# A change to a kernel

A Trainium2 kernel in raw Bass. Each change is traced through the code before it is run; then its result is given, and at the end why.

## The inputs

From the reference program:

~~~python
D_MODEL = 1024
BATCH = 1
SEQ = 1024
DEPTH = 2
DEC_BATCH = 1
DEC_SEQ = 64
PAST_LEN = 2048
CHUNK = 64
N_EVEN = (DEPTH + 1) // 2
N_ODD = DEPTH // 2
EPS = 1e-6
A_HEADS = 16
A_KV_HEADS = 4
A_HEAD_DIM = 64
A_GROUP = A_HEADS // A_KV_HEADS
A_WIDTH = A_HEADS * A_HEAD_DIM
WINDOW = 128
WIN_CHUNKS = -(-WINDOW // CHUNK)
WIN_ROWS = WIN_CHUNKS * CHUNK
B_HEADS = 4
B_DK = 128
B_DV = 256
B_WIDTH = B_HEADS * B_DV
B_LOWRANK = 16
B_GATE_NORM = 16.0
C_WIDTH = 1536
C_BLOCKS = 8
C_BLOCK = C_WIDTH // C_BLOCKS
CONV_W = 4
LRU_C = 8.0
MIX_EVEN = A_WIDTH + B_WIDTH
SPLIT_EVEN = (A_WIDTH, A_KV_HEADS * A_HEAD_DIM, A_KV_HEADS * A_HEAD_DIM,
              B_HEADS * B_DK, B_HEADS * B_DK, B_WIDTH, B_LOWRANK, MIX_EVEN)
IN_EVEN = sum(SPLIT_EVEN)
IN_ODD = 2 * C_WIDTH
kernel_name = "hybrid_swa_gla_rglru_stream_step"
~~~

The reference program's inputs, by name, type and shape:

~~~text
x_prompt: float32 [1, 1024, 1024]
x_sample: float32 [1, 64, 1024]
cache_swa_k: float32 [1, 1, 128, 4, 64]
cache_swa_v: float32 [1, 1, 128, 4, 64]
state_gla: float32 [1, 1, 4, 128, 256]
cache_conv: float32 [1, 1, 3, 1536]
state_lru: float32 [1, 1, 1536]
norm_even: float32 [1, 1024]
w_in_even: float32 [1, 1024, 5648]
w_gate_lr: float32 [1, 16, 512]
b_gate_lr: float32 [1, 512]
sinks: float32 [1, 16]
gla_norm: float32 [1, 256]
w_out_even: float32 [1, 2048, 1024]
norm_odd: float32 [1, 1024]
w_in_odd: float32 [1, 1024, 3072]
conv_w: float32 [1, 4, 1536]
conv_b: float32 [1, 1536]
w_rg_a: float32 [1, 8, 192, 192]
b_rg_a: float32 [1, 1536]
w_rg_i: float32 [1, 8, 192, 192]
b_rg_i: float32 [1, 1536]
lru_lambda: float32 [1, 1536]
w_out_odd: float32 [1, 1536, 1024]
norm_final: float32 [1024]
~~~

## The kernel

This version passes the check below. Parts that the changes do not touch are left out, as marked.

~~~python
from contextlib import ExitStack
import numpy as np
import concourse.bass as bass
from concourse import mybir
F32 = mybir.dt.float32
F32R = mybir.dt.float32r
ALU = mybir.AluOpType
ACT = mybir.ActivationFunctionType
AX = mybir.AxisListType
P = 128
DM = 1024
SEQ, DEC = 1024, 64
LIVE = SEQ + DEC
NCH = 3
CW = 364
TOK = NCH * CW
KD = DM // P
EPS = 1e-6
CHUNK = 64
NCK = LIVE // CHUNK
A_HEADS, A_KV, A_DIM = 16, 4, 64
WIN = 128
# ... lines 23 to 27 left out
MIX = 16
OFF_Q, OFF_K, OFF_V, OFF_BQ, OFF_BK, OFF_BV, OFF_LR, OFF_G = 0, 1024, 1280, 1536, 2048, 2560, 3584, 3600
PIECE = 1024
PC_LR, PC_K, PC_V = 0, 1, 3
PC_A, A_PCS = 5, 4
PC_B0 = PC_A + A_KV * A_PCS
# ... lines 34 to 39 left out
USE_A = (2, 1)
USE_A1 = (USE_A[0] + 2, USE_A[1] + 2)
USE_B0 = USE_A1[0] + 4 * (A_KV - 1)
USE_B = (USE_B0 + 3, USE_A1[1])
# ... lines 44 to 49 left out
VC_SINK = 30
VC_C = 46
VB = 12
VC_ALL = VC_C + KC * VB
CC_ID, CC_CAUSAL, CC_DIST = 0, 128, 256
# ... lines 55 to 70 stand in the diff
    return 3 + 3 * m + n
def tile_rows(t):
    return DEC if t == NT - 1 else P
def build_program(nc, xT, weights, vecs_d, consts_d, wlr_d, kc_d, vc_d, sg_d,
                  yT, k_out, v_out, gla_p_out, gla_s_out, conv_out, lru_out):
    k_all = nc.dram_tensor("k_scratch", (A_KV, A_DIM, SEQ + WIN + DEC), F32).ap()
    x1_d = nc.dram_tensor("x1_scratch", (KD, P, TOK), F32).ap()
    ctx = ExitStack()
    with ctx:
        at_byte = [32 * -(-nc.sbuf_base // 32)]
        def sb(name, shape, dt=F32, at=None):
            size = 4 * int(np.prod(shape[1:]))
            if at is None:
                at = at_byte[0]
                at_byte[0] += 32 * -(-size // 32)
            return nc.alloc_sbuf_tensor_at(name, shape, dt, offset=at)
        def sem(name):
            return ctx.enter_context(nc.semaphore(name))
        H = sb("H", [P, MIX, TOK], F32R)
        y_at = at_byte[0]
        Y = sb("Y", [P, MIX, TOK])
        Yr = sb("Yr", [P, MIX, TOK], F32R, at=y_at)
        raw = sb("raw", [P, 2, PIECE])
        w_hi = sb("w_hi", [P, 2, PIECE], F32R)
        w_lo = sb("w_lo", [P, 2, PIECE], F32R)
        vecs = sb("vecs", [P, VC_ALL])
        consts = sb("consts", [P, CC_ALL])
# ... lines 98 to 106 stand in the diff
        cur_n = sb("cur_n", [P, 3, 4])
        lamt = sb("lamt", [P, KC])
        cvo = sb("cvo", [P, KC, 2 * EXT])
        lro = sb("lro", [P, KC, 2])
        arena_at = at_byte[0]
        arena = sb("arena", [P, ARENA])
        ur = sb("ur", [P, 2, 3, TOK], F32R, at=arena_at)
        def part(at, *shape):
            n = int(np.prod(shape))
            assert at + n <= ARENA
            v = arena[:, at:at + n]
            if len(shape) == 2:
                return v.rearrange("p (a b) -> p a b", a=shape[0])
            if len(shape) == 3:
                return v.rearrange("p (a b c) -> p a b c", a=shape[0], b=shape[1])
            return v
        X = part(0, KD, TOK)
        sq = part(KD * TOK, TOK)
        res = part(9 * TOK, 2, TOK)
        acc = part(ARENA - 2 * TOK, TOK)
        rb = part(ARENA - TOK, TOK)
        diag = part(9 * TOK, NT, P)
# ... lines 129 to 143 stand in the diff
        kg = part(3 * TOK, TOK)
        kd = part(4 * TOK, TOK)
        sq2 = part(2 * TOK, 2, TOK)
        gs = part(5 * TOK, 2, TOK)
        tb = part(7 * TOK, 2, TOK)
        Vb = part(7 * TOK, NT, 256)
        o0 = 7 * TOK + NT * 256
        kdT = part(o0, 2, P)
        aT = part(o0 + 512, 2, P)
        St = part(o0 + 768, 3, 256)
        Sst = part(o0 + 1536, 256)
        qs, ks = gs[:, 0, :], gs[:, 1, :]
        elast = part(o0 + 1792, NCK)
        qf = part(o0 + 1792 + NCK, NCK)
        kf = part(o0 + 1792 + 2 * NCK, NCK)
        etile = part(o0 + 1792 + 3 * NCK, NT)
        assert o0 + 1792 + 3 * NCK + NT <= ARENA - 2 * TOK
        xc = part(6 * TOK, 1104)
        tr, ti, aa, th, sa = (part(6 * TOK + 1104 + n * TOK, TOK) for n in range(5))
        gc = th
        U = Y[:, 12:15, :]
        cgz = Y[:, 15, :]
        ps = ctx.enter_context(nc.psum_tensor("ps", [P, 8, 512], F32))
        sets = [ps[:, 0:3, :], ps[:, 3:6, :]]
        def chunks(ap):
# ... lines 169 to 174 stand in the diff
        w_in = [sem("w_in0"), sem("w_in1")]
        x_in = [sem(f"x_in{b}") for b in range(KD)]
        vecs_in, consts_in, wlr_in, vcache_in = sem("vecs_in"), sem("consts_in"), sem("wlr_in"), sem("vcache_in")
        k_all_in, kz_in, gstate_in = sem("k_all_in"), sem("kz_in"), sem("gstate_in")
        res_in = [sem("res_in0"), sem("res_in1")]
        x1_saved, k_saved, v_saved, gla_saved = sem("x1_saved"), sem("k_saved"), sem("v_saved"), sem("gla_saved")
        small_saved, y_saved = sem("small_saved"), sem("y_saved")
        ones_set, w_hi_done, w_split = sem("ones_set"), sem("w_hi_done"), sem("w_split")
        half_done, piece_done = sem("half_done"), sem("piece_done")
        drained = [sem("drained0"), sem("drained1")]
        acc_zero, sq_done, acc_done, ssq_done = sem("acc_zero"), sem("sq_done"), sem("acc_done"), sem("ssq_done")
        ms_done, std_done, rt_done, diag_done = sem("ms_done"), sem("std_done"), sem("rt_done"), sem("diag_done")
# ... lines 187 to 197 stand in the diff
            "bias_ready", "lora_done", "z_act", "z_sub", "gc_done"))
        q_ready, k0_ready, q0_ready, ks_done, e_done, kd_done, s0_ready, b_gate = (sem(n) for n in (
            "q_ready", "k0_ready", "q0_ready", "ks_done", "e_done", "kd_done", "s0_ready", "b_gate"))
        el_done, y_zeroed = sem("el_done"), sem("y_zeroed")
        at_done, kdt_done, at_masked, kdT_done = (sem(n) for n in (
            "at_done", "kdt_done", "at_masked", "kdT_done"))
        tf_set, f_done = sem("tf_set"), sem("f_done")
        gds_done, s_upd, go_done, go_saved = sem("gds_done"), sem("s_upd"), sem("go_done"), sem("go_saved")
        sq2_done, sq2_added, gn_done, gn_std, gn_rstd, gs_done, bn_done, b_done = (sem(n) for n in (
            "sq2_done", "sq2_added", "gn_done", "gn_std", "gn_rstd", "gs_done", "bn_done", "b_done"))
        y_hi_done, y_lo_done = sem("y_hi_done"), sem("y_lo_done")
        lam_act, nsp_ready, cur_ready, xc_zeroed = (sem(n) for n in (
            "lam_act", "nsp_ready", "cur_ready", "xc_zeroed"))
        cv_step, cv_done, u_hi_done, u_lo_done, cvo_done = (sem(n) for n in (
            "cv_step", "cv_done", "u_hi_done", "u_lo_done", "cvo_done"))
        c_tanh, c_a, c_w, c_sqrt, c_iu, c_b, c_scan, c_gy, c_y = (sem(n) for n in (
# ... lines 214 to 216 left out
        def _(sp):
# ... lines 218 to 225 left out
        def _(pool):
# ... lines 227 to 247 left out
        def _(pe):
            def project(s, kts, piece, rhs_hi, rhs_lo, st, first=True, last=True, at0=0, ready=None, half_end=3):
                for n, k in enumerate(kts):
# ... lines 251 to 255 left out
                    for m, (lw, rx) in enumerate(((w_hi, rhs_hi), (w_lo, rhs_hi), (w_hi, rhs_lo))):
                        for c in range(NCH):
                            mm = pe.matmul(sets[st][:, c, 0:CW], lw[:, s, w], rx[:, k, c * CW:(c + 1) * CW],
# ... lines 259 to 263 left out
            H_hi, H_lo = H[:, 0:KD, :], H[:, KD:2 * KD, :]
# ... lines 265 to 268 left out
            def sum_squares(n):
                pe.wait_ge(acc_done, KD * (n + 1))
                for t in range(NT):
                    m = TOK - SEQ if t == NT - 1 else P
                    mm = pe.matmul(ps[0:m, 7, t:t + 1], acc[:, t * P:t * P + m], ones[:, 0:1], start=True, stop=True)
                mm.then_inc(ssq_done, 1)
            def broadcast(n, bank):
# ... lines 276 to 279 left out
                mm = pe.matmul(ps[:, bank, CW:CW + TOK - SEQ], ones, diag[:, NT - 1, 0:TOK - SEQ],
                               start=True, stop=True)
                mm.then_inc(bc_done, 1)
            def project_v(piece, base, between=None):
                for t in range(NT):
# ... lines 285 to 289 left out
                    for k in K8:
                        if t == 0 and k % 2 == 0:
                            pe.wait_ge(w_split, 2 * piece + (k // 2 + 1))
                        wk = slice((k % 4) * 256, (k % 4) * 256 + 256)
                        s = 1 - k // 4
                        for n, (lx, rw) in enumerate(((H_hi, w_hi), (H_hi, w_lo), (H_lo, w_hi))):
                            mm = pe.matmul(ps[0:m, 6 + t % 2, 0:256], lx[:, k, t * P:t * P + m], rw[:, s, wk],
                                           start=(k == 0 and n == 0), stop=(k == KD - 1 and n == 2))
                        if t == NT - 1 and k % 2:
# ... lines 299 to 306 stand in the diff
                             ready=(h_lo_done, 0))
                if k == KD - 1:
                    mm.then_inc(piece_done, 1)
            for k in range(3):
                low_rank_input(k)
            for k in K8:
                if k + 3 < KD:
                    low_rank_input(k + 3)
                b = project(1, [k], PC_K, H_hi, H_lo, 1, first=(k == 0), last=(k == KD - 1), at0=k)
            b.then_inc(piece_done, 1)
            pe.wait_ge(drained[0], 1)
            for k in K8:
# ... lines 319 to 322 left out
                a = project(0, [k], PC_K + 1, H_hi, H_lo, 0, first=(k == 0), last=(k == KD - 1), at0=k)
            a.then_inc(piece_done, 1)
            pe.wait_ge(rb_done, 1)
            project_v(PC_V, 0)
            for n in range(A_PCS):
# ... lines 328 to 367 stand in the diff
                pe.wait_ge(drained[0], before)
                for c in range(NCH):
# ... lines 370 to 413 stand in the diff
                project_v(piece, NT * (i + 1), None if last else lambda: low_rank(i + 1, u0))
                pe.wait_ge(q_ready, i + 1)
                if not last:
                    pe.wait_ge(drained[0], u0 + 1)
                pe.wait_ge(v_free, NT * (i + 2))
                T0 = NT * i
                def front(t):
                    r = tile_rows(t)
# ... lines 422 to 424 left out
                    cols = slice(t * P, t * P + r)
                    mm = pe.matmul(ps[0:r, t % 2, 0:r], kg[:, cols], qg[:, cols], start=True, stop=True)
                    if r == P:
                        mm = pe.matmul(ps[0:CHUNK, t % 2, CHUNK:P], kd[:, t * P:t * P + CHUNK],
                                       qg[:, t * P + CHUNK:(t + 1) * P], start=True, stop=True)
                    mm.then_inc(at_done, 1)
                    pe.transpose(ps[0:r, 2 + 3 * (t % 2), 0:P], ks[:, cols], ident).then_inc(kdt_done, 1)
                def back(t):
# ... lines 433 to 445 left out
                    for e in range(2):
# ... lines 447 to 452 left out
                        mm = pe.matmul(ps[:, 3 + t % 2, e * P:e * P + r], state, qs[:, t * P:t * P + r],
# ... lines 454 to 468 left out
                for c in range(NCH):
                    mm = pe.matmul(sets[1][:, c, 0:CW], ones, sq2[:, 0, c * CW:(c + 1) * CW], start=True, stop=True)
# ... lines 471 to 501 left out
            def out_tile(s, kt, half, k, piece, ready):
                row = half * kt + k
                mm = project(1 - s, [row], piece, H, Yr, s, first=(row == 0), last=(row == 2 * kt - 1), at0=k,
# ... lines 505 to 509 left out
            def odd_group(i, p, first=False):
# ... lines 511 to 513 left out
                for n in range(3):
                    if first and n < 2:
                        for k in K8:
# ... lines 517 to 520 left out
                            mm = project(1 - n, [k], piece + n, H_hi, H_lo, n, first=(k == 0), last=(k == KD - 1),
# ... lines 522 to 526 left out
                for m in range(3):
                    kts = ((0, 1), (0, 1, 2), (1, 2))[m]
                    for n in range(2):
# ... lines 530 to 533 left out
                        project((p + 2 * m) % 2, kts, piece + 3 + 2 * m, U_hi, U_lo, v % 2, at0=4 * n,
                                half_end=None).then_inc(piece_done if n else half_done, 1)
# ... lines 536 to 541 left out
            with pe.Fori(1, 2) as i:
# ... lines 543 to 548 left out
        def _(act):
            act.wait_ge(ones_set, 1)
            act.activation(lamt[:, 0:1], ones[:, 0:1], ACT.Square)
            act.dma_start(vecs[:, :], vecs_d).then_inc(vecs_in, 16)
# ... lines 553 to 559 stand in the diff
            def norm_roots(n):
                act.wait_ge(ms_done, n + 1)
                act.activation(rT[:, 0:NT - 1], rT[:, 0:NT - 1], ACT.Sqrt)
                act.activation(rT[0:TOK - SEQ, NT - 1:NT], rT[0:TOK - SEQ, NT - 1:NT], ACT.Sqrt).then_inc(std_done, 1)
            def norm_copy(n, bank):
                act.wait_ge(bc_done, n + 1)
                act.activation(rb[:, 0:SEQ].rearrange("p (a n) -> p a n", a=2), ps[:, 6:8, :], ACT.Copy)
                act.activation(rb[:, SEQ:TOK], ps[:, bank, CW:CW + TOK - SEQ], ACT.Copy).then_inc(rb_done, 1)
            act.wait_ge(vecs_in, 16)
            for b in range(KD):
                act.wait_ge(x_in[b], 16)
                split_h(0, b)
                if b:
                    act.wait_ge(acc_done, b)
                act.activation(sq, X[:, b, :], ACT.Square).then_inc(sq_done, 1)
            act.dma_start(k_all[:, :, SEQ:SEQ + WIN], kc_d).then_inc(k_all_in, 16)
            act.dma_start(V[:, 8, :], vc_d).then_inc(vcache_in, 16)
            act.wait_ge(piece_done, PC_LR + 1)
            act.activation(chunks(blr_raw), setv(0), ACT.Copy).then_inc(drained[0], 1)
            norm_roots(0)
            norm_copy(0, 5)
            for b in range(2):
                act.wait_ge(drained[1 - b], b + 1)
                for dst, c0, c1, d0, done in ((k_all, 0, SEQ, 0, k_all_in), (k_all, SEQ, LIVE, SEQ + WIN, k_all_in),
                                              (k_out, SEQ - WIN, LIVE, 0, k_saved)):
                    act.dma_start(dst[2 * b:2 * b + 2, :, d0:d0 + c1 - c0].rearrange("g d n -> (g d) n"),
# ... lines 586 to 595 stand in the diff
                if t < NT - 1:
                    act.wait_ge(v_done, t + 1)
                else:
                    act.wait_ge(piece_done, PC_V + 2)
                act.activation(V[0:r, t if t < 8 else 9, :], ps[0:r, 6 + t % 2, 0:256], ACT.Copy,
                               scale=rT[0:r, t:t + 1]).then_inc(v_free, 1)
            act.wait_ge(v_free, NT)
            act.dma_start(v_out[0:P, :], V[:, 7, :]).then_inc(v_saved, 16)
            act.dma_start(v_out[P:P + DEC, :], V[0:DEC, 9, :]).then_inc(v_saved, 16)
            def gate_tanh_of(st, use):
                act.wait_ge(drained[st], use)
                act.activation(gt, gz, ACT.Tanh, scale=0.5).then_inc(gate_tanh, 1)
            for n in range(2):
                gate_tanh_of(n, USE_A[n] + 1)
            def gate_bias(h):
                act.activation(cur_b[:, 0:1], vecs[:, bass.ds(VC_BLR + h, 1)], ACT.Copy).then_inc(bias_ready, 1)
            def log_gate(h, steps=range(3)):
                if 0 in steps:
                    act.wait_ge(lora_done, h + 1)
                    act.dma_start(wlr_cur[:, :], one(wlr_d, h + 1)).then_inc(wlr_in, 16)
                    act.activation(chunks(E), setv(0), ACT.Abs, bias=cur_b[:, 0:1]).then_inc(z_act, 1)
                if 1 in steps:
                    act.wait_ge(z_act, 3 * h + 1)
                    act.activation(E, E, ACT.Exp, scale=-1.0).then_inc(z_act, 1)
                if 2 in steps:
                    act.wait_ge(z_act, 3 * h + 2)
# ... lines 622 to 666 stand in the diff
                act.wait_ge(gc_done, h + 1)
# ... lines 668 to 675 stand in the diff
                if t < NT - 1:
                    act.wait_ge(v_done, (NT - 1) * (i + 1) + t + 1)
                else:
                    act.wait_ge(piece_done, PC_B + B_PCS * i + 2)
                act.activation(Vb[0:r, t, :], ps[0:r, 6 + t % 2, 0:256], ACT.Copy, scale=rT[0:r, t:t + 1])\
# ... lines 681 to 684 left out
            def head(i, last):
                piece = PC_B + B_PCS * i
                act.dma_start(Sst, one(sg_d, i)).then_inc(gstate_in, 16)
# ... lines 688 to 820 left out
            for b in range(KD):
                act.wait_ge(xn_done, b + 1)
                act.dma_start(yT[b], X[:, b, :]).then_inc(y_saved, 16)
            act.wait_ge(y_saved, 16 * KD)
            act.wait_ge(small_saved, 32)
            act.wait_ge(gla_saved, 32 * B_HEADS)
            act.wait_ge(k_saved, 32)
# ... lines 828 to 835 stand in the diff
                dve.wait_ge(h_hi_done, KD * n + b + 1)
                dve.scalar_tensor_tensor(H[:, KD + b, :], X[:, b, :], vecs[:, VC_N[n] + b:VC_N[n] + b + 1],
                                         H[:, b, :].bitcast(F32), ALU.mult, ALU.subtract).then_inc(h_lo_done, 1)
            def norm_factors(n):
                dve.wait_ge(ssq_done, n + 1)
                parts = [(slice(0, P), slice(0, NT - 1)), (slice(0, TOK - SEQ), slice(NT - 1, NT))]
                for r, c in parts:
                    mm = dve.tensor_scalar(rT[r, c], ps[r, 7, c], 1.0 / DM, EPS, ALU.mult, ALU.add)
                mm.then_inc(ms_done, 1)
                dve.wait_ge(std_done, n + 1)
                for r, c in parts:
                    mm = dve.reciprocal(rT[r, c], rT[r, c])
                mm.then_inc(rt_done, 1)
                dve.wait_ge(rt_done, n + 1)
                dve.tensor_tensor(diag, ident.rearrange("p (a n) -> p a n", a=1).to_broadcast([P, NT, P]),
                                  rT[:, :].rearrange("p (a n) -> p a n", n=1).to_broadcast([P, NT, P]),
# ... lines 852 to 856 left out
            for b in range(KD):
                split_h(0, b)
                if b:
                    dve.wait_ge(acc_done, b)
                dve.wait_ge(sq_done, b + 1)
                dve.tensor_tensor(acc, acc, sq, ALU.add).then_inc(acc_done, 1)
# ... lines 863 to 874 stand in the diff
            dve.tensor_tensor(chunks(kT[:, 0, :]), setv(1), chunks(rb), ALU.mult).then_inc(drained[1], 1)
            dve.wait_ge(piece_done, PC_K + 2)
            dve.tensor_tensor(chunks(kT[:, 1, :]), setv(0), chunks(rb), ALU.mult).then_inc(drained[0], 1)
            dve.tensor_tensor(blrT, blr_raw, rb, ALU.mult).then_inc(blr_ready, 1)
            def gate_in(st, piece, before):
                dve.wait_ge(piece_done, piece + 1)
                if before is not None:
                    dve.wait_ge(gated, before)
                dve.tensor_tensor(chunks(gz), setv(st), chunks(rb), ALU.mult).then_inc(drained[st], 1)
# ... lines 884 to 974 stand in the diff
            dve.memset(kf, 1.0).then_inc(tf_set, 1)
            dve.wait_ge(tf_set, 2)
            def log_gate(h, use):
                dve.wait_ge(z_act, 3 * h + 1)
                dve.tensor_scalar(chunks(Ei), setv(0), cur_b[:, 0:1], 0.0, ALU.add, ALU.min).then_inc(drained[0], 1)
                dve.wait_ge(z_act, 3 * h + 3)
                dve.wait_ge(drained[0], use)
                dve.tensor_tensor(Ei, Ei, E, ALU.subtract).then_inc(z_sub, 1)
                dve.wait_ge(z_sub, h + 1)
                for c in range(0, TOK, CHUNK):
                    e = min(c + CHUNK, TOK)
                    last = dve.tensor_tensor_scan(E[:, c:e], ones[:, 0:e - c], Ei[:, c:e], 0.0, ALU.mult, ALU.add)
                last.then_inc(gc_done, 1)
# ... lines 988 to 1019 left out
            def head(i, last):
# ... lines 1021 to 1058 left out
                def gate_in(n):
                    dve.wait_ge(piece_done, piece + 3 + n)
                    dve.tensor_tensor(chunks(gs[:, n, :]), setv(1 - n), chunks(rb), ALU.mult)\
                       .then_inc(drained[1 - n], 1)
                def gate(n):
                    dve.wait_ge(b_gate, 2 * i + n + 1)
                    dve.scalar_tensor_tensor(gs[:, n, :], tb[:, n, :], 1.0, gs[:, n, :], ALU.add, ALU.mult)\
                       .then_inc(gs_done, 1)
# ... lines 1067 to 1073 left out
                def scale():
# ... lines 1075 to 1174 left out
            def group(g, last):
# ... lines 1176 to 1182 left out
                for n in range(3):
                    st = n % 2
# ... lines 1185 to 1268 left out
        kt = w.shape[0] // P
# ... lines 1270 to 1313 left out
    vecs = np.zeros((P, VC_ALL), dt)
# ... lines 1315 to 1326 left out
    consts = np.zeros((P, CC_ALL), np.float32)
# ... lines 1328 to 1363 left out
~~~

## The check

Each version is built for the chip and then run in the instruction-level simulator with its race detector on. The run must end, and the outputs must be finite and agree with the reference within bounds. A version can fail by a data race, a semaphore race, a deadlock, NaN or inf, wrong values, a read of memory that it has not written, or a refusal by the build. The simulator fills memory that was never written with NaN and refuses most reads of bytes that still belong to an earlier tile.

## Change 1, to the kernel above

~~~diff
--- before.py
+++ after.py
@@ -55,16 +55,14 @@
 CC_SLOPE = CC_DIST + 2 * P
 CC_ALL = CC_SLOPE + A_HEADS
 NT = 9
-ATT_UNITS = 2 * NT
-K0_STEPS = 8
-LR_STEP = 2 * K0_STEPS + 1
+UNITS = 4 * NT
+HEADS = 4
+SLOTS = 2 * NT
 ARENA = 14400
 def one(t, k):
     return t[bass.ds(k, 1)].rearrange("a p n -> p (a n)")
 def slot(t, k, a=0, b=None):
     return t[:, bass.ds(k, 1), a:t.shape[2] if b is None else b].rearrange("p a n -> p (a n)")
-def unit(u):
-    return u % NT, u // NT
 def key_cols(t):
     return (P, 2 * P) if t == 0 else (0, WIN + DEC) if t == NT - 1 else (0, 2 * P)
 def c_use(m, n):
@@ -98,9 +96,8 @@
         ones = sb("ones", [P, P])[:, :]
         wlr_cur = sb("wlr_cur", [P, P])
         rT = sb("rT", [P, NT])
-        sm = sb("sm", [P, 3, 12])
+        sm = sb("sm", [P, 3, 5, HEADS])
         nsink = sb("nsink", [P, A_HEADS])
-        cur_sink = sb("cur_sink", [P, 3, 4])
         cur_b = sb("cur_b", [P, 4])
         cur = sb("cur", [P, 3, VB])
         nsp = sb("nsp", [P, KC, 4])
@@ -129,15 +126,16 @@
         blr_raw = part(9 * TOK + NT * P, TOK)
         blrT = part(ARENA - 2 * TOK, TOK)
         KW = SEQ + WIN + DEC
-        q = part(0, 2, TOK)
+        q_at = part(0, 2, TOK)
         kz = part(2184, 2, KW)
-        Vz = part(4616, 10, 192)
-        Ssb = part(6536, 3, 2, 256)
-        PT = part(8072, 2, 512)
+        Ssb = part(4616, 3, HEADS, 2 * P)
+        PT = part(7688, 2, 2, 4 * P)
+        bt = part(9736, 2, HEADS, 2 * P)
         V = Y[:, 8:11, :].rearrange("p a n -> p (a n)")[:, 0:2560].rearrange("p (a n) -> p a n", a=10)
         gt = Y[:, 12, :]
         gz = Y[:, 13, :]
         kT = Y[:, 14:16, :]
+        q_of = [kT, q_at, kT, q_at]
         E = part(0, TOK)
         Ei = part(TOK, TOK)
         qg = part(2 * TOK, TOK)
@@ -169,6 +167,8 @@
             return ap.rearrange("p (c n) -> p c n", c=NCH)
         def setv(s):
             return sets[s][:, :, 0:CW]
+        def by_head(ap):
+            return ap.rearrange("p (h n) -> p h n", n=P)
         ident = consts[:, CC_ID:CC_ID + P]
         causal = consts[:, CC_CAUSAL:CC_CAUSAL + P]
         dist = consts[:, CC_DIST:CC_DIST + 2 * P]
@@ -187,11 +187,10 @@
         bc_done, rb_done, rt_init, xn_done = sem("bc_done"), sem("rb_done"), sem("rt_init"), sem("xn_done")
         h_hi_done, h_lo_done = sem("h_hi_done"), sem("h_lo_done")
         v_done, v_free = sem("v_done"), sem("v_free")
-        a_zeroed, vz_ready, gate_tanh = sem("a_zeroed"), sem("vz_ready"), sem("gate_tanh")
+        bt_ready, gate_tanh = sem("bt_ready"), sem("gate_tanh")
         gated, blr_ready, es_done = sem("gated"), sem("blr_ready"), sem("es_done")
-        sink_neg, sink_cur = sem("sink_neg"), sem("sink_cur")
-        s_done, s_free, mx_done, nm_done, ds_done = (sem(n) for n in (
-            "s_done", "s_free", "mx_done", "nm_done", "ds_done"))
+        sink_neg = sem("sink_neg")
+        s_done, nm_done, ds_done = (sem(n) for n in ("s_done", "nm_done", "ds_done"))
         exp_done, den_done, rcp_done, p_done = sem("exp_done"), sem("den_done"), sem("rcp_done"), sem("p_done")
         pt_done, pt_free, o_done, o_free = sem("pt_done"), sem("pt_free"), sem("o_done"), sem("o_free")
         bias_ready, lora_done, z_act, z_sub, gc_done = (sem(n) for n in (
@@ -299,8 +298,6 @@
                             mm.then_inc((half_done, piece_done)[k // 2 % 2], 1)
                     if t < NT - 1:
                         mm.then_inc(v_done, 1)
-            pe.sem_inc(pt_done, 3)
-            pe.sem_inc(o_done, 2)
             pe.wait_ge(ones_set, 1)
             def low_rank_input(k):
                 mm = project(0, [k], PC_LR, H_hi, H_lo, 0, first=(k == 0), last=(k == KD - 1), at0=k,
@@ -328,40 +325,54 @@
                 in_block(1 - n % 2, n % 2, PC_A + n, USE_A[n % 2] + n // 2)
             pe.wait_ge(v_free, NT)
             pe.wait_ge(drained[1], USE_A1[1])
-            pe.wait_ge(a_zeroed, 3)
-            def scores(u, U):
-                t, b = unit(u)
+            def scores(U):
+                g, t = divmod(U, NT)
                 r = tile_rows(t)
-                pe.wait_ge(s_free, U + 1)
+                if t == 0:
+                    pe.wait_ge(drained[0], USE_A1[0] + 4 * g)
+                    pe.wait_ge(kz_in, 32 * g + 32)
+                if U:
+                    pe.wait_ge(nm_done, HEADS * U)
                 k0, k1, c0 = (SEQ, KW, 0) if t == NT - 1 else ((t - 1) * P, (t + 1) * P, 0)
                 if t == 0:
                     k0, c0 = 0, P
-                pe.matmul(ps[0:r, 3 + u % 2, :].rearrange("p (j n) -> p j n", j=2)[:, :, c0:c0 + k1 - k0],
-                          q[:, b, t * P:t * P + r], kz[:, :, k0:k1], start=True, stop=True).then_inc(s_done, 1)
+                for b in range(2):
+                    for j in range(2):
+                        rows = slice(64 * j, 64 * j + 64)
+                        mm = pe.matmul(ps[0:r, 3 + j, 2 * P * b + c0:2 * P * b + c0 + k1 - k0],
+                                       q_of[g][rows, b, t * P:t * P + r], kz[rows, g % 2, k0:k1],
+                                       start=True, stop=True)
+                mm.then_inc(s_done, 1)
             def key_tiles(t):
                 if t == NT - 1:
                     return [(0, 8, P), (1, 9, DEC)]
                 return ([(0, t - 1, P)] if t else []) + [(1, t, P)]
-            def transposes(u, U):
-                t, _ = unit(u)
-                pe.wait_ge(pt_free, U + 1)
+            def transposes(U):
+                t = U % NT
+                r = tile_rows(t)
+                if U:
+                    pe.wait_ge(pt_free, U)
                 pe.wait_ge(p_done, U + 1)
                 for kt, _, rows in key_tiles(t):
                     for j in range(2):
-                        mm = pe.transpose(ps[0:rows, 5 + u % 2, (2 * kt + j) * P:(2 * kt + j + 1) * P],
-                                          Ssb[:, u % 3, j, kt * P:kt * P + rows], ident)
+                        for b in range(2):
+                            at = (2 * j + b) * P
+                            mm = pe.transpose(ps[0:rows, 5 + kt, at:at + r],
+                                              Ssb[0:r, U % 3, 2 * b + j, kt * P:kt * P + rows], ident[0:r, 0:r])
                 mm.then_inc(pt_done, 1)
-            def mix_values(u, U):
-                t, _ = unit(u)
+            def mix_values(U):
+                g, t = divmod(U, NT)
                 r = tile_rows(t)
-                pe.wait_ge(pt_free, U + 3)
-                pe.wait_ge(o_free, U + 1)
+                pe.wait_ge(pt_free, U + 1)
+                if U:
+                    pe.wait_ge(o_free, U)
                 tiles = key_tiles(t)
                 for n, (kt, tile, rows) in enumerate(tiles):
                     for j in range(2):
-                        mm = pe.matmul(ps[:, 7, 0:r], Vz[0:rows, tile, 64 * (1 - j):64 * (1 - j) + P],
-                                       PT[0:rows, u % 2, (2 * kt + j) * P:(2 * kt + j) * P + r],
-                                       start=(n == 0 and j == 0), stop=(n == len(tiles) - 1 and j == 1))
+                        mm = pe.matmul(by_head(ps[64 * j:64 * j + 64, 7, 0:2 * P])[:, :, 0:r],
+                                       V[0:rows, tile, A_DIM * g:A_DIM * (g + 1)],
+                                       by_head(PT[0:rows, U % 2, kt, 2 * P * j:2 * P * (j + 1)])[:, :, 0:r],
+                                       start=(n == 0), stop=(n == len(tiles) - 1))
                 mm.then_inc(o_done, 1)
             def low_rank(h, before):
                 pe.wait_ge(wlr_in, 16 * h + 16)
@@ -370,44 +381,42 @@
                     mm = pe.matmul(sets[0][:, c, 0:CW], wlr_cur[:, :], blrT[:, c * CW:(c + 1) * CW],
                                    start=True, stop=True)
                 mm.then_inc(lora_done, 1)
-            def attend(g, blocks, steps):
-                pe.wait_ge(drained[0], USE_A1[0] + 4 * g)
-                pe.wait_ge(kz_in, 32 * g + 32)
-                pe.wait_ge(vz_ready, g + 1)
-                U = ATT_UNITS * g
-                tiles = -(-3 * KD // steps)
-                for s in range(ATT_UNITS + 3):
-                    if s < ATT_UNITS:
-                        scores(s, U + s)
-                    if 0 <= s - 2 < ATT_UNITS:
-                        transposes(s - 2, U + (s - 2))
-                    if s >= 3:
-                        mix_values(s - 3, U + (s - 3))
-                    if s < blocks * steps:
-                        n, f = s // steps, s % steps
-                        piece = PC_A + A_PCS * (g + 1) + n
-                        if f == 0:
-                            pe.wait_ge(drained[0], USE_A1[0] + 4 * g + n)
-                        for x in range(tiles * f, min(tiles * (f + 1), 3 * KD)):
-                            k, m = x // 3, x % 3
-                            if k % 4 == 0 and m == 0:
-                                pe.wait_ge(w_split, 2 * piece + (k // 4 + 1))
-                            lw, rx = ((w_hi, H_hi), (w_lo, H_hi), (w_hi, H_lo))[m]
-                            for c in range(NCH):
-                                mm = pe.matmul(sets[0][:, c, 0:CW], lw[:, 1 - n % 2, k * P:(k + 1) * P],
-                                               rx[:, k, c * CW:(c + 1) * CW], start=(x == 0), stop=(x == 3 * KD - 1))
-                            if (k, m) == (3, 2):
-                                mm.then_inc(half_done, 1)
-                        if f == steps - 1:
-                            mm.then_inc(piece_done, 1)
-                    if blocks == 2 and s == LR_STEP:
-                        pe.wait_ge(blr_ready, 1)
-                        low_rank(0, USE_B0 + 2)
-            with pe.Fori(0, A_KV - 1) as g:
-                attend(g, A_PCS, 5)
-            attend(A_KV - 1, 2, K0_STEPS)
-            pe.wait_ge(pt_free, A_KV * ATT_UNITS + 2)
-            pe.wait_ge(o_free, A_KV * ATT_UNITS + 1)
+            def fill(g, slot):
+                per = 6 if g < A_KV - 1 else 3
+                n, f = divmod(slot, 24 // per)
+                if n == (4 if g < A_KV - 1 else 2):
+                    return
+                piece = PC_A + A_PCS * (g + 1) + n
+                if f == 0:
+                    pe.wait_ge(drained[0], USE_A1[0] + 4 * g + n)
+                for x in range(per * f, per * (f + 1)):
+                    k, m = x // 3, x % 3
+                    if k % 4 == 0 and m == 0:
+                        pe.wait_ge(w_split, 2 * piece + (k // 4 + 1))
+                    lw, rx = ((w_hi, H_hi), (w_lo, H_hi), (w_hi, H_lo))[m]
+                    for c in range(NCH):
+                        mm = pe.matmul(sets[0][:, c, 0:CW], lw[:, 1 - n % 2, k * P:(k + 1) * P],
+                                       rx[:, k, c * CW:(c + 1) * CW], start=(x == 0), stop=(x == 3 * KD - 1))
+                    if (k, m) == (3, 2):
+                        mm.then_inc(half_done, 1)
+                if per * (f + 1) == 3 * KD:
+                    mm.then_inc(piece_done, 1)
+            for u in range(UNITS):
+                g, t = divmod(u, NT)
+                scores(u)
+                if u >= 2:
+                    mix_values(u - 2)
+                fill(g, 2 * t)
+                if u >= 1:
+                    transposes(u - 1)
+                fill(g, 2 * t + 1)
+            transposes(UNITS - 1)
+            mix_values(UNITS - 2)
+            pe.wait_ge(blr_ready, 1)
+            low_rank(0, USE_B0 + 2)
+            mix_values(UNITS - 1)
+            pe.wait_ge(pt_free, UNITS)
+            pe.wait_ge(o_free, UNITS)
             def gla_head(i, last):
                 u0, u1 = USE_B[0] + 3 * i, USE_B[1] + 3 * i
                 piece = PC_B + B_PCS * i
@@ -553,7 +562,6 @@
             for b in range(1, KD):
                 act.dma_start(X[:, b, :], xT[b]).then_inc(x_in[b], 16)
             act.dma_start(consts[:, :], consts_d).then_inc(consts_in, 16)
-            act.sem_inc(pt_free, 2)
             def split_h(n, b):
                 act.activation(H[:, b, :], X[:, b, :], ACT.Copy, scale=vecs[:, VC_N[n] + b:VC_N[n] + b + 1])\
                    .then_inc(h_hi_done, 1)
@@ -586,10 +594,17 @@
                                   kT[:, b, c0:c1]).then_inc(done, 16)
             def load_keys(g):
                 for j in range(2):
-                    act.dma_start(kz[64 * j:64 * j + 64, j, :], one(k_all, g)).then_inc(kz_in, 16)
+                    act.dma_start(kz[64 * j:64 * j + 64, g % 2, :], k_all[g]).then_inc(kz_in, 16)
+            def bias_table(g):
+                for h in range(HEADS):
+                    col = CC_SLOPE + HEADS * g + h
+                    last = act.activation(bt[:, g % 2, h, :], dist, ACT.Copy, scale=consts[:, col:col + 1])
+                last.then_inc(bt_ready, 1)
             act.wait_ge(k_all_in, 80)
-            act.wait_ge(a_zeroed, 3)
+            act.wait_ge(h_lo_done, KD)
+            act.wait_ge(acc_done, KD)
             load_keys(0)
+            load_keys(1)
             act.wait_ge(rt_done, 1)
             for t in range(NT):
                 r = tile_rows(t)
@@ -622,45 +637,43 @@
                     act.activation(E, E, ACT.Ln, bias=1.0).then_inc(z_act, 1)
             act.dma_start(wlr_cur[:, :], wlr_d[0]).then_inc(wlr_in, 16)
             act.activation(cur_b[:, 0:1], vecs[:, VC_BLR:VC_BLR + 1], ACT.Copy).then_inc(bias_ready, 1)
-            def attend(g, more):
-                U = ATT_UNITS * g
-                for s in range(ATT_UNITS + 3):
-                    if s < ATT_UNITS:
-                        t, r3 = unit(s)[0], s % 3
-                        r = tile_rows(t)
-                        c0, c1 = key_cols(t)
-                        act.wait_ge(ds_done, U + s + 1)
-                        for j in range(2):
-                            act.activation(Ssb[0:r, r3, j, c0:c1], Ssb[0:r, r3, j, c0:c1], ACT.Exp,
-                                           bias=sm[0:r, r3, 2 + j:3 + j], scale=float(A_DIM) ** -0.5,
-                                           accum_out=sm[0:r, r3, 6 + j:7 + j])
-                        act.activation(sm[0:r, r3, 8:10], sm[0:r, r3, 4:6], ACT.Exp).then_inc(exp_done, 1)
-                    if not more and s > LR_STEP:
-                        log_gate(0, [s - LR_STEP - 1])
-                    if more and s in (5, 10):
-                        gate_tanh_of(0, USE_A1[0] + 4 * g + s // 5)
-                    if more and s == ATT_UNITS - 1:
-                        load_keys(g + 1)
-                    if 2 <= s < ATT_UNITS + 2:
-                        u = s - 2
-                        t, _ = unit(u)
-                        r = tile_rows(t)
-                        act.wait_ge(pt_done, U + u + 4)
-                        act.wait_ge(o_done, U + u + 1)
-                        if t == NT - 1:
-                            for kt, rows in ((0, P), (1, DEC)):
-                                last = act.activation(
-                                    PT[0:rows, u % 2, 2 * kt * P:2 * (kt + 1) * P].rearrange(
-                                        "p (j n) -> p j n", j=2)[:, :, 0:r],
-                                    ps[0:rows, 5 + u % 2, 2 * kt * P:2 * (kt + 1) * P].rearrange(
-                                        "p (j n) -> p j n", j=2)[:, :, 0:r], ACT.Copy)
-                        else:
-                            c = 2 * P if t == 0 else 0
-                            last = act.activation(PT[:, u % 2, c:512], ps[:, 5 + u % 2, c:512], ACT.Copy)
-                        last.then_inc(pt_free, 1)
-            with act.Fori(0, A_KV - 1) as g:
-                attend(g, True)
-            attend(A_KV - 1, False)
+            def exponents(U):
+                t, r3 = U % NT, U % 3
+                r = tile_rows(t)
+                c0, c1 = key_cols(t)
+                for h in range(HEADS):
+                    act.wait_ge(nm_done, HEADS * U + h + 1)
+                    act.activation(Ssb[0:r, r3, h, c0:c1], Ssb[0:r, r3, h, c0:c1], ACT.Exp,
+                                   bias=sm[0:r, r3, 0, h:h + 1], scale=-1.0, accum_out=sm[0:r, r3, 2, h:h + 1])
+                act.wait_ge(ds_done, U + 1)
+                act.activation(sm[0:r, r3, 3, :], sm[0:r, r3, 1, :], ACT.Exp).then_inc(exp_done, 1)
+            def copy_pt(U):
+                t = U % NT
+                r = tile_rows(t)
+                act.wait_ge(pt_done, U + 1)
+                if U >= 2:
+                    act.wait_ge(o_done, U - 1)
+                for kt in range(1 if t == 0 else 0, 2):
+                    rows = DEC if (kt, t) == (1, NT - 1) else P
+                    last = act.activation(by_head(PT[0:rows, U % 2, kt, :])[:, :, 0:r],
+                                          by_head(ps[0:rows, 5 + kt, :])[:, :, 0:r], ACT.Copy)
+                last.then_inc(pt_free, 1)
+            act.wait_ge(blr_ready, 1)
+            bias_table(0)
+            for u in range(UNITS):
+                g, t = divmod(u, NT)
+                more = g < A_KV - 1
+                if more and t in (2, 4):
+                    gate_tanh_of(0, USE_A1[0] + 4 * g + t // 2)
+                exponents(u)
+                if t == 3 and more:
+                    bias_table(g + 1)
+                if t == 1 and 0 < g < A_KV - 1:
+                    load_keys(g + 1)
+                if u >= 1:
+                    copy_pt(u - 1)
+            copy_pt(UNITS - 1)
+            log_gate(0)
             act.wait_ge(v_saved, 32)
             act.wait_ge(k_saved, 32)
             def decays(h):
@@ -668,8 +681,7 @@
                 act.activation(Ei, E, ACT.Exp, scale=-1.0 / GATE_NORM).then_inc(e_done, 1)
                 act.wait_ge(e_done, 2 * h + 1)
                 act.activation(E, E, ACT.Exp, scale=1.0 / GATE_NORM).then_inc(e_done, 1)
-            act.wait_ge(vz_ready, A_KV)
-            act.wait_ge(o_free, A_KV * ATT_UNITS + 1)
+            act.wait_ge(o_free, UNITS)
             act.wait_ge(y_zeroed, 1)
             def values(i, t):
                 r = tile_rows(t)
@@ -828,8 +840,6 @@
             act.wait_ge(v_saved, 32)
         @block.vector
         def _(dve):
-            dve.sem_inc(s_free, 2)
-            dve.sem_inc(o_free, 1)
             dve.memset(acc, 0.0).then_inc(acc_zero, 1)
             dve.memset(rT[:, :], 1.0).then_inc(rt_init, 1)
             def split_h(n, b):
@@ -863,12 +873,8 @@
             dve.wait_ge(consts_in, 16)
             norm_factors(0)
             dve.wait_ge(h_lo_done, KD)
-            dve.memset(kz[64:P, 0, :], 0.0).then_inc(a_zeroed, 1)
-            dve.memset(kz[0:64, 1, :], 0.0).then_inc(a_zeroed, 1)
-            dve.memset(Vz[:, :, :], 0.0).then_inc(a_zeroed, 1)
             dve.tensor_scalar(nsink[:, :], vecs[:, VC_SINK:VC_SINK + A_HEADS], -1.0, None, ALU.mult)\
                .then_inc(sink_neg, 1)
-            dve.wait_ge(a_zeroed, 3)
             dve.wait_ge(sink_neg, 1)
             dve.wait_ge(rb_done, 1)
             dve.wait_ge(piece_done, PC_K + 1)
@@ -884,91 +890,83 @@
             def gate(k):
                 dve.wait_ge(gate_tanh, k + 1)
                 dve.scalar_tensor_tensor(slot(Y, k), gt, 1.0, gz, ALU.add, ALU.mult).then_inc(gated, 1)
-            def q_in(b, st, piece):
+            def q_in(g, b, st, piece):
                 dve.wait_ge(piece_done, piece + 1)
-                dve.tensor_tensor(chunks(q[:, b, :]), setv(st), chunks(rb), ALU.mult).then_inc(drained[st], 1)
-            def attend(g, more):
-                U = ATT_UNITS * g
-                dve.wait_ge(gated, 2 * g + 2)
-                dve.tensor_copy(Vz[:, 0:9, 64:128], V[:, 0:9, bass.ds(A_DIM * g, A_DIM)])
-                dve.tensor_copy(Vz[0:64, 9, 64:128], V[0:64, 9, bass.ds(A_DIM * g, A_DIM)]).then_inc(vz_ready, 1)
-                dve.tensor_copy(cur_sink[:, 0, :], vecs[:, bass.ds(VC_SINK + 4 * g, 4)])
-                dve.tensor_copy(cur_sink[:, 2, :], consts[:, bass.ds(CC_SLOPE + 4 * g, 4)])
-                dve.tensor_copy(cur_sink[:, 1, :], nsink[:, bass.ds(4 * g, 4)]).then_inc(sink_cur, 1)
-                dve.wait_ge(sink_cur, g + 1)
-                for s in range(ATT_UNITS + 4):
-                    if s >= 4:
-                        u = s - 4
-                        t, b = unit(u)
-                        r = tile_rows(t)
-                        dve.wait_ge(o_done, U + u + 3)
-                        y = slot(Y, 2 * g + b, t * P, t * P + r)
-                        dve.tensor_tensor(y, ps[:, 7, 0:r], y, ALU.mult).then_inc(o_free, 1)
-                    if not more and s in (K0_STEPS, 2 * K0_STEPS):
-                        n = s // K0_STEPS - 1
-                        if n == 0:
-                            dve.wait_ge(k_saved, 32)
-                        dve.wait_ge(piece_done, PC_B0 + n + 1)
-                        dve.tensor_tensor(chunks(kT[:, n, :]), setv(0), chunks(rb), ALU.mult)\
-                           .then_inc(drained[0], 1)
-                    if more and s and s % 5 == 0:
-                        piece = PC_A + A_PCS * (g + 1) + (s // 5 - 1)
-                        if s < 15:
-                            gate_in(0, piece, 2 * g + (s // 5 + 1))
-                        else:
-                            q_in(s // 5 - 3, 0, piece)
-                    if s < ATT_UNITS:
-                        (t, b), r3 = unit(s), s % 3
-                        r = tile_rows(t)
-                        c0, c1 = key_cols(t)
-                        dve.wait_ge(s_done, U + s + 1)
-                        dve.wait_ge(pt_done, U + s + 1)
-                        for j in range(2):
-                            last = dve.scalar_tensor_tensor(
-                                Ssb[0:r, r3, j, c0:c1], dist[0:r, c0:c1], cur_sink[0:r, 2, 2 * b + j:2 * b + j + 1],
-                                ps[0:r, 3 + s % 2, j * 256 + c0:j * 256 + c1], ALU.mult, ALU.add)
-                        last.then_inc(s_free, 1)
-                        dve.wait_ge(s_free, U + s + 3)
-                        dve.tensor_reduce(sm[0:r, r3, 0:2], Ssb[0:r, r3, :, c0:c1], AX.X, ALU.max).then_inc(mx_done, 1)
-                        dve.wait_ge(mx_done, U + s + 1)
-                        dve.scalar_tensor_tensor(sm[0:r, r3, 2:4], sm[0:r, r3, 0:2], -float(A_DIM) ** -0.5,
-                                                 cur_sink[0:r, 1, 2 * b:2 * b + 2], ALU.mult, ALU.min)\
-                           .then_inc(nm_done, 1)
-                        dve.wait_ge(nm_done, U + s + 1)
-                        dve.tensor_tensor(sm[0:r, r3, 4:6], sm[0:r, r3, 2:4], cur_sink[0:r, 0, 2 * b:2 * b + 2],
-                                          ALU.add).then_inc(ds_done, 1)
-                    if 0 <= s - 1 < ATT_UNITS:
-                        u = s - 1
-                        t, r3 = unit(u)[0], u % 3
-                        r = tile_rows(t)
-                        c0, c1 = key_cols(t)
-                        dve.wait_ge(exp_done, U + u + 1)
-                        dve.tensor_tensor(sm[0:r, r3, 8:10], sm[0:r, r3, 8:10], sm[0:r, r3, 6:8], ALU.add)\
-                           .then_inc(den_done, 1)
-                        dve.wait_ge(den_done, U + u + 1)
-                        dve.reciprocal(sm[0:r, r3, 10:12], sm[0:r, r3, 8:10]).then_inc(rcp_done, 1)
-                        dve.wait_ge(rcp_done, U + u + 1)
-                        for j in range(2):
-                            last = dve.tensor_scalar(Ssb[0:r, r3, j, c0:c1], Ssb[0:r, r3, j, c0:c1],
-                                                     sm[0:r, r3, 10 + j:11 + j], 0.5, ALU.mult, ALU.mult)
-                        last.then_inc(p_done, 1)
-                    if more and s in (6, 11):
-                        gate(2 * g + (s // 5 + 1))
+                dve.tensor_tensor(chunks(q_of[g][:, b, :]), setv(st), chunks(rb), ALU.mult).then_inc(drained[st], 1)
+            def logits(U):
+                g, t = divmod(U, NT)
+                r3, r = U % 3, tile_rows(t)
+                c0, c1 = key_cols(t)
+                if t == 0:
+                    dve.wait_ge(bt_ready, g + 1)
+                dve.wait_ge(s_done, U + 1)
+                if U >= 3:
+                    dve.wait_ge(pt_done, U - 2)
+                for h in range(HEADS):
+                    b, j = h // 2, h % 2
+                    col = HEADS * g + h
+                    dve.tensor_tensor_reduce(Ssb[0:r, r3, h, c0:c1], ps[0:r, 3 + j, 2 * P * b + c0:2 * P * b + c1],
+                                             bt[0:r, g % 2, h, c0:c1], -float(A_DIM) ** -0.5, nsink[0:r, col:col + 1],
+                                             ALU.add, ALU.min, accum_out=sm[0:r, r3, 0, h:h + 1]).then_inc(nm_done, 1)
+                dve.wait_ge(nm_done, HEADS * U + HEADS)
+                dve.tensor_tensor(sm[0:r, r3, 1, :], sm[0:r, r3, 0, :],
+                                  vecs[0:r, VC_SINK + HEADS * g:VC_SINK + HEADS * (g + 1)], ALU.add)\
+                   .then_inc(ds_done, 1)
+            def normalize(U):
+                t, r3 = U % NT, U % 3
+                r = tile_rows(t)
+                c0, c1 = key_cols(t)
+                dve.wait_ge(exp_done, U + 1)
+                dve.tensor_tensor(sm[0:r, r3, 3, :], sm[0:r, r3, 3, :], sm[0:r, r3, 2, :], ALU.add)\
+                   .then_inc(den_done, 1)
+                dve.wait_ge(den_done, U + 1)
+                dve.reciprocal(sm[0:r, r3, 4, :], sm[0:r, r3, 3, :]).then_inc(rcp_done, 1)
+                dve.wait_ge(rcp_done, U + 1)
+                w = c1 - c0
+                dve.tensor_tensor(Ssb[0:r, r3, :, c0:c1], Ssb[0:r, r3, :, c0:c1],
+                                  sm[0:r, r3, 4, :].rearrange("p (h n) -> p h n", n=1).to_broadcast([r, HEADS, w]),
+                                  ALU.mult).then_inc(p_done, 1)
+            def attended(U):
+                g, t = divmod(U, NT)
+                r = tile_rows(t)
+                dve.wait_ge(o_done, U + 1)
+                y = Y[:, 2 * g:2 * g + 2, t * P:t * P + r]
+                dve.scalar_tensor_tensor(y, by_head(ps[:, 7, 0:2 * P])[:, :, 0:r], 0.5, y, ALU.mult, ALU.mult)\
+                   .then_inc(o_free, 1)
             for n in range(2):
                 gate_in(n, PC_A + n, n or None)
                 gate(n)
+            dve.wait_ge(k_saved, 32)
+            dve.wait_ge(k_all_in, 80)
             for n in range(2):
-                q_in(n, n, PC_A + 2 + n)
+                q_in(0, n, n, PC_A + 2 + n)
             dve.wait_ge(v_free, NT)
             dve.wait_ge(vcache_in, 16)
-            for st in range(2):
-                dve.wait_ge(drained[st], USE_A1[st])
-            with dve.Fori(0, A_KV - 1) as g:
-                attend(g, True)
-            attend(A_KV - 1, False)
+            dve.wait_ge(gated, 2)
+            for u in range(UNITS):
+                g, t = divmod(u, NT)
+                piece = PC_A + A_PCS * (g + 1)
+                if g < A_KV - 1:
+                    if t in (2, 4):
+                        gate_in(0, piece + t // 2 - 1, 2 * g + t // 2 + 1)
+                    if t in (6, 8):
+                        q_in(g + 1, t // 2 - 3, 0, piece + t // 2 - 1)
+                elif t in (4, 8):
+                    n = t // 4 - 1
+                    dve.wait_ge(piece_done, PC_B0 + n + 1)
+                    dve.tensor_tensor(chunks(kT[:, n, :]), setv(0), chunks(rb), ALU.mult).then_inc(drained[0], 1)
+                if u:
+                    normalize(u - 1)
+                logits(u)
+                if g < A_KV - 1 and t in (2, 4):
+                    gate(2 * g + t // 2 + 1)
+                if u >= 2:
+                    attended(u - 2)
+            normalize(UNITS - 1)
+            attended(UNITS - 2)
+            attended(UNITS - 1)
             dve.wait_ge(v_saved, 32)
             dve.wait_ge(k_saved, 32)
-            dve.wait_ge(vz_ready, A_KV)
             dve.memset(Y[:, KD:MIX, LIVE:TOK], 0.0).then_inc(y_zeroed, 1)
             dve.wait_ge(y_zeroed, 1)
             dve.memset(qf, 1.0).then_inc(tf_set, 1)
~~~

### Trace

1. The hunks in order.
 - Constants: `UNITS` = 36 (4 groups × 9 tiles) replaces `ATT_UNITS`; `unit` goes.
 - SBUF: `sm` is [P,3,5,4] and `cur_sink` goes.
 - Arena: `kz` [2,KW] at 2184, `Ssb` at 4616, `PT` at 7688, `bt` at 9736. `Vz` goes, and `q_of` alternates `kT` and `q_at`.
 - Semaphores: `bt_ready` comes; `a_zeroed`, `vz_ready`, `sink_cur`, `s_free`, `mx_done` go, with the initial `sem_inc`s.
 - PE: scores go to banks 3 and 4, transposes to 5 and 6, values to 7; `fill` spreads projections over bank set 0.
 - ACT: `load_keys(0)` and `load_keys(1)` are issued together; `bias_table`, `exponents` and `copy_pt` are new.
 - DVE: `tensor_tensor_reduce` forms logits and the negative maximum; `normalize` and `attended` follow.

2. Space in the arena, in fp32 words. KW = 1216, so `kz` ends at 2184 + 2432 = 4616. `Ssb` is 3·4·256 = 3072, ending at 7688; `PT` is 2048, ending at 9736; `bt` is 2048, ending at 11784. `blrT` starts at 14400 − 2184 = 12216. `sm` grows from 36 to 60 words while 12 go with `cur_sink`, a negligible sum.

3. Could `bt` or `kz` overwrite live data? `diag` is 9828..10980 and `blr_raw` 10980..12072. ACT waits `blr_ready` before `bias_table(0)`; that increment follows the read of `blr_raw`, and it depends on `rb_done`, after the broadcasts of `diag`. `consts` is also covered, since DVE waited `consts_in` earlier. For `kz` over X, ACT waits `h_lo_done` ≥ 8 and `acc_done` ≥ 8, which cover the DVE readers and, through `sq_done` and `h_hi_done`, its own. Both overlaps are closed.

4. Projection counts. For g<3, six steps per slot give four slots per piece: piece 0 ends in the second slot of t=1, and DVE drains it at t=2. Pieces 1, 2, 3 end at t=3, 5, 7 and drain at t=4, 6, 8. For g=3, eight slots per piece end at t=3 and t=7, drained at 4 and 8. `drained[0]` is 1 (low rank), 2 (K), 3 (gate), 4 (q), hence `USE_A1[0]` = 4. Scores for g=1 want 8, reached at t=8 of g=0. `low_rank` wants 16+2 = 18, reached at t=8 of g=3. The counts agree.

5. Unit pipeline, u=0: `scores(0)` raises `s_done`; `logits(0)` raises `nm_done` to 4; `exponents(0)` raises `exp_done`. At u=1, `scores(1)` wants `nm_done` 4; DVE runs `normalize(0)`, then `logits(1)`; PE transposes unit 0 after `p_done` 1; ACT runs `exponents(1)` and `copy_pt(0)`. At u=2, `mix_values(0)` wants `pt_free` 1, and `attended(0)` follows it. At u=20, `logits(20)` wants `pt_done` 18, already raised by `transposes(17)`; `copy_pt(19)` wants `o_done` 18, from `mix_values(17)`. At the end `mix_values(35)` wants `o_free` 35 from `attended(34)`, whose input was issued before it. No cycle appears.

6. PSUM. Row tiles j=0 and j=1 write banks 3 and 4 separately, so row tiles never share a bank. In bank 7 the two j outputs cover different quadrants (0:64 and 64:128), so `start=(n == 0)` for each clears only its own bits; the Trainium skill's PSUM page scopes the clear to bank × written quadrants. Bank reuse is gated by `nm_done`, `pt_free` and `o_free`.

7. Values. Ssb holds −(s+bt)/8, the reduction starts from `nsink`, and ACT applies scale −1 with that bias, which gives exp(x − max). The factor 0.5 moved from the probabilities into `attended`. Transpose order 2j+b matches `by_head` over b in `mix_values`. The builder's exact argument semantics for `tensor_tensor_reduce` are not printed; its operands, one PSUM and one SBUF input, are legal for VectorE.

8. Removed waits. V tile 8 comes by DMA; PE no longer has `vz_ready`. DVE waits `vcache_in` before `logits(0)`, and PE waits `nm_done` before any later scores, so the read at t=8 is ordered. `kT` is reused for q only after `k_saved` 32 and `k_all_in` 80 (16 + 4·16 = 80). Ordered as well.

9. Now the key loads. `load_keys(0)` issues two DMAs into slot 0 and `load_keys(1)` two into slot 1, all `.then_inc(kz_in, 16)`, with nothing between the calls. `scores(0)` waits `kz_in` ≥ 32, the total being 64. Can other increments make that 32? Each DMA's sixteen come from engines finishing independently, and the skill's DMA page says completion is not FIFO per issuing engine, and that two in-flight DMAs sharing one semaphore can satisfy a threshold early. So mixed partial counts can meet 32 while part of `kz[:, 0, :]` is still arriving.

10. Is there another wait that closes this? Before `scores(0)` PE waits `v_free`, `drained[1]`, `drained[0]` and `kz_in`; none depends on these four DMAs. DVE's `k_all_in` wait concerns earlier ones. ACT never waits `kz_in` in the printed lines. The old text had one group in flight: `load_keys(g + 1)` came at the end of group g, after its scores had met 32g+32. The protection went with that placement.

11. Later groups: `load_keys(2)` comes at u=10 after `exponents(10)`, hence after PE passed `kz_in` ≥ 64 at u=9, so all four earlier loads are complete. Groups 2 and 3 then have one group in flight each. `kz` slot 0 was last read at u=8, so there is no overwrite. Only the threshold 32 is ambiguous.

12. Weighing: the pipeline, layouts and arithmetic appear consistent. The one fault is the `kz_in` ≥ 32 wait with 64 outstanding on one semaphore, present on every schedule as an ambiguous wait, with possible stale keys as its consequence. The forecast is a reported semaphore race at the first `scores`; it passes only if the detector takes the DMAs of one queue to finish in order.

Verdict before the run: it fails with a semaphore race (chance of passing: 24 in 100).

### Result

The version failed with a semaphore race.

~~~text
SemaphoreRace: PE (I-945) waits for semaphore $115 kz_in >= 32, which can be met by Activation (I-7722) (incremented it to 16), Activation (I-7723) (incremented it to 32) and also by Activation (I-7724) (incremented it to 48), Activation (I-7725) (incremented it to 64): on hardware the wait may pass after either.
~~~

## Trying a fix

Step 9 found this fault: PE I-945 is the `kz_in` >= 32 wait of `scores(0)`, Activation I-7722 and I-7723 are `load_keys(0)`, and I-7724 and I-7725 are `load_keys(1)`. ACT must see the first pair's 32 before issuing the second; one wait keeps the semaphore and both slots.

~~~diff
--- before.py
+++ after.py
@@ -605,4 +605,5 @@
             act.wait_ge(acc_done, KD)
             load_keys(0)
+            act.wait_ge(kz_in, 32)
             load_keys(1)
             act.wait_ge(rt_done, 1)
~~~

The increments to 48 and 64 now come after the 32 that `scores(0)` counts. `scores(9)` counts all 64, and `load_keys(2)` and `load_keys(3)` follow PE's waits for 64 and 96 through `nm_done`. The new wait needs only two DMAs already issued, so no deadlock should arise, and no count or space changes. The remaining risk is a fault hidden behind this report, chiefly the reduction's semantics or a wait removed from DVE. Chance of passing: 80 in 100.

The patched version passed the check.

The pass confirms the one-line cure: 48 and 64 can no longer stand in for the 32 that `scores(0)` counts. Both slots are still filled ahead, but the first two groups' loads no longer overlap, and ACT's V copies, which follow in program order, wait for group 0's keys. A semaphore per slot would keep that overlap. The pass is the simulator's; the patched version was not run on a chip.

## Why change 1 failed

The deciding rule is that a later increment is harmless to a wait when it is ordered after that wait, or after the increments that the wait counted. Here it was ordered after neither. The Trainium skill's DMA page supplies the reason: completion is not FIFO per issuing engine. Before the change `load_keys(g + 1)` stood at `s == ATT_UNITS - 1`, behind `ds_done` of units whose scores had passed the wait.

A chip could be harmed: PE could read `kz` before group 0's keys landed. The projections in between do not order it (not run on a chip).

The trace in hindsight. Step 9 decided it. Step 10 found what had protected the old placement, and step 11 rightly limited the ambiguity to threshold 32. Recounted: arena ends 4616, 7688, 9736 and 11784, `drained[0]` 8 and 18, `k_all_in` 80, `o_done` 18 for `copy_pt(19)`; all hold. The first result settles step 12's doubt: for this wait the checker does not take the queue's four loads as finishing in order. Step 7 leaned on `tensor_tensor_reduce` semantics that are not printed, and the patched version's pass supports it in the simulator only.

To carry over. When a change prefetches a second buffer on a semaphore that counts DMAs cumulatively, compare each wait's threshold with the total that all the DMAs issued on that semaphore by that moment can reach; if it exceeds the threshold, and the extra increments are not ordered after those that the wait counts, the wait does not say which load landed.
